# A change to a kernel

A Trainium2 kernel in raw Bass for eight cores. Each change is traced through the code before it is run; then its result is given, and at the end why.

## The inputs

From the reference program:

~~~python
D_MODEL = 1024
BATCH = 1
SEQ = 512
DEPTH = 2
N_EVEN = (DEPTH + 1) // 2
N_ODD = DEPTH // 2
D_FF = 2816
MIX_WIDTH = D_MODEL
ATTN_WIDTH = MIX_WIDTH // 2
DIFF_HEADS = 4
DIFF_HEAD_DIM = ATTN_WIDTH // (2 * DIFF_HEADS)
DIFF_V_DIM = 2 * DIFF_HEAD_DIM
POOL_WIDTH = MIX_WIDTH - ATTN_WIDTH
POOL_GROUPS = 4
POOL_GROUP_DIM = POOL_WIDTH // POOL_GROUPS
POOL_WINDOWS = (2, 4, 8, 16)
EVEN_IN = 3 * ATTN_WIDTH + POOL_WIDTH
CONV_WIDTH = 3
CONV_DIM = D_MODEL
Q_BLOCK = 128
EPS = 1e-6
kernel_name = "hybrid_diffattn_pool_shortconv_macaron"
_drawn_inputs = setup_inputs
def setup_inputs(seed: int = 0) -> dict:
    key = jax.random.key(seed)
    ks = iter(jax.random.split(key, 32))
    f32 = jnp.float32
    def nrm(shape, fan_in):
        return jax.random.normal(next(ks), shape, f32) * (fan_in ** -0.5)
    def gain(shape):
        return jnp.ones(shape, f32) + 0.05 * jax.random.normal(next(ks), shape, f32)
    return {
        "x": jax.random.normal(next(ks), (BATCH, SEQ, D_MODEL), f32),
        "ffn1_norm": gain((DEPTH, D_MODEL)),
        "ffn1_w_gate": nrm((DEPTH, D_MODEL, D_FF), D_MODEL),
        "ffn1_w_up": nrm((DEPTH, D_MODEL, D_FF), D_MODEL),
        "ffn1_w_down": nrm((DEPTH, D_FF, D_MODEL), D_FF),
        "ffn2_norm": gain((DEPTH, D_MODEL)),
        "ffn2_w_gate": nrm((DEPTH, D_MODEL, D_FF), D_MODEL),
        "ffn2_w_up": nrm((DEPTH, D_MODEL, D_FF), D_MODEL),
        "ffn2_w_down": nrm((DEPTH, D_FF, D_MODEL), D_FF),
        "mix_norm": gain((DEPTH, D_MODEL)),
        "even_w_in": nrm((N_EVEN, D_MODEL, EVEN_IN), D_MODEL),
        "even_w_out": nrm((N_EVEN, MIX_WIDTH, D_MODEL), MIX_WIDTH),
        "q_gain": gain((N_EVEN, DIFF_HEAD_DIM)),
        "k_gain": gain((N_EVEN, DIFF_HEAD_DIM)),
        "subln_gain": gain((N_EVEN, DIFF_V_DIM)),
        "lambda_q1": 0.1 * jax.random.normal(next(ks), (N_EVEN, DIFF_HEAD_DIM), f32),
        "lambda_k1": 0.1 * jax.random.normal(next(ks), (N_EVEN, DIFF_HEAD_DIM), f32),
        "lambda_q2": 0.1 * jax.random.normal(next(ks), (N_EVEN, DIFF_HEAD_DIM), f32),
        "lambda_k2": 0.1 * jax.random.normal(next(ks), (N_EVEN, DIFF_HEAD_DIM), f32),
        "w_pool": nrm((N_EVEN, POOL_GROUPS, POOL_GROUP_DIM, POOL_GROUP_DIM), POOL_GROUP_DIM),
        "pool_scale": gain((N_EVEN, POOL_WIDTH)),
        "odd_w_in": nrm((N_ODD, D_MODEL, 3 * CONV_DIM), D_MODEL),
        "conv_w": nrm((N_ODD, CONV_WIDTH, CONV_DIM), CONV_WIDTH),
        "odd_w_out": nrm((N_ODD, CONV_DIM, D_MODEL), CONV_DIM),
    }
def setup_inputs(seed=0):
    import zlib
    import numpy as np
    out = dict(_drawn_inputs(seed))
    spreads = {}
    factors = {'lambda_k2': 3.644}
    for name, (base, spread) in spreads.items():
        noise = np.random.default_rng([zlib.crc32(name.encode()), seed]).standard_normal(out[name].shape)
        drawn = base * np.exp(spread * noise) if base else spread * noise
        out[name] = __import__('jax').numpy.asarray(drawn.astype(out[name].dtype))
    for name, factor in factors.items():
        out[name] = (out[name] * factor).astype(out[name].dtype)
    return out
~~~

## The kernel

This version passes the check below. Parts that the changes do not touch are left out, as marked.

~~~python
from contextlib import ExitStack
import numpy as np
from concourse import mybir
F32 = mybir.dt.float32
F32R = mybir.dt.float32r
ALU = mybir.AluOpType
ACT = mybir.ActivationFunctionType
AX_X = mybir.AxisListType.X
CORES = 8
P = 128
D = 1024
T = 512
FF = 2816
NB = D // P
TB = T // P
FT = FF // P
GROUPS = (4, 3, 3, 3, 3, 3, 3)
HEADS = 4
HD = 64
WINDOWS = (2, 4, 8, 16)
CONV = 3
EPS = 1e-6
X_BLOCKS = (0, 1, 2, 4, 6, 8)
LAM_INIT = 0.8 - 0.6
MASKED = -1e30
OWN = T // CORES
ROWS = OWN + CONV - 1
POOL_ROWS = ROWS + max(WINDOWS) - 1
UNIT = 8 * P
CHUNK = 512
HALVES = D // CHUNK
HALF_NB = NB // 2
CHUNKS = [(c, min(CHUNK, FF - c)) for c in range(0, FF, CHUNK)]
RAW = 20
GX_SLOTS = 8
X_SLOTS = 2
EXTRA = GX_SLOTS + X_SLOTS
SPLIT = 4
MORE_SPLIT = 3
LAG = 2
LEAD = 3
PAIR_LEAD = 5
LAST_LEAD = 7
FFN_UNITS = 3 * D * FF // (P * UNIT)
U_GU = [3 * sum(GROUPS[:q]) for q in range(len(GROUPS))]
U_DOWN = [u + 2 * tiles for u, tiles in zip(U_GU, GROUPS)]
U_K = FFN_UNITS
U_Q = U_K + 4
U_V = U_Q + 4
U_U = U_V + 4
U_EVEN_OUT = U_U + 4
U_FFN = [U_EVEN_OUT + 8, U_EVEN_OUT + 8 + FFN_UNITS]
U_ODD = U_FFN[1] + FFN_UNITS
U_ODD_OUT = U_ODD + 24
U_FFN.append(U_ODD_OUT + 8)
ODD_ORDER = (("c", 0), ("h", 0), ("c", 1), ("h", 1), ("b", 0), ("b", 1))
ODD_END = {which: U_ODD + 4 * (i + 1) for i, which in enumerate(ODD_ORDER)}
ODD_END["c", 0] += 2
UNITS = U_FFN[2] + FFN_UNITS
FFN_GU = 2 * NB * FF // UNIT
FFN_DOWN = FFN_UNITS - FFN_GU
FIRST_EXTRA = U_U + RAW
BEFORE_X = 10
FIRST_MORE = U_EVEN_OUT + 4
MORE_OVER_H = 2
WHOLE = {U_EVEN_OUT, U_EVEN_OUT + 1, U_FFN[0], U_FFN[0] + 4}
WHOLE |= {U_ODD + u for u in (9, 14)} | {U_ODD_OUT + u for u in (1, 5)}
WHOLE |= {U_FFN[2] + u for u in (1, 3, 4, 9, 17, 25, 33)}
N_NORMS = 6
COL_CONV = N_NORMS * NB
COL_PSCALE = COL_CONV + CONV * NB
COL_QGAIN = COL_PSCALE + HEADS
COL_KGAIN, COL_SUB, N_COLS = COL_QGAIN + 1, COL_QGAIN + 2, COL_QGAIN + 3
# ... lines 74 to 80 stand in the diff
KV_BANK, Q_BANK, STAT_BANK, U_BANK = 0, 4, 5, 7
X_OWN_BANK = 6
KT_BANKS = (6, 7)
QT_BANK = 4
SCORE_BANK = 4
POOL_BANK = 7
WT_BANKS = (6, 6, 3, 3)
O_BANKS, OT_BANKS = (0, 2), (1, 3)
EVEN_OUT = ((0, 4), (0, 6), (1, 4), (0, 0), (1, 0), (0, 2), (1, 6), (1, 2))
PAIR_HEADS = 2
TURN_BANKS = (4, 5)
RES_BANKS = (6, 7)
ODD_BANKS = ((0, 1, 2), (6, 7, 3))
ZT_BANK, BT_BANK = 4, 5
FACTOR_BANK = 3
def tile_bank(t):
    return (*GATE_BANKS, DOWN_BANKS[0])[t] if t <= FIRST_TILES else GATE_BANKS[(t - FIRST_TILES - 1) % 2]
def tile_end(t, u, kinds):
    return u + kinds if t >= FIRST_TILES else len(FIRST_KS)
def down_order(tiles):
    early = range(len(DOWN_BANKS))
    return ([(m, k) for m in early for k in range(tiles - 1)] + [(m, tiles - 1) for m in early]
            + [(m, k) for m in range(len(DOWN_BANKS), NB) for k in range(tiles)])
def stream_plan():
    units = []
    def tile(name, layer, col):
        units.append([(name, layer, k, col, P) for k in range(NB)])
    def rows(name, layer, k, nk, col, width=CHUNK):
        units.append([(name, layer, k + j, col, width) for j in range(nk)])
    def chunk(name, layer, col, width=CHUNK, ks=(0, NB)):
        nk = UNIT // width
        for k in range(ks[0], ks[1], nk):
            rows(name, layer, k, nk, col, width)
    def ffn(which, layer):
        gate, up, down = (f"{which}_w_{kind}" for kind in ("gate", "up", "down"))
        for ks in ((0, HALF_NB), (HALF_NB, NB)):
            chunk(gate, layer, 0, CHUNK, ks)
            chunk(up, layer, 0, CHUNK, ks)
        for col, width in CHUNKS[1:]:
            chunk(gate, layer, col, width)
            chunk(up, layer, col, width)
        for n in range(HALVES):
            chunk(down, layer, n * CHUNK, CHUNK, (0, FT))
    def out_projection(name, order):
        for ks in order:
            for n in range(HALVES):
                chunk(name, 0, n * CHUNK, CHUNK, ks)
    for q, n in enumerate(GROUPS):
        first = sum(GROUPS[:q])
        if q == 0:
            for ks in FIRST_KS:
                units.append([(f"ffn1_w_{kind}", 0, k, t * P, P)
                              for k in ks for t in range(FIRST_TILES) for kind in ("gate", "up")])
        for t in range(max(first, FIRST_TILES), first + n):
            for kind in ("gate", "up"):
                tile(f"ffn1_w_{kind}", 0, t * P)
        tiles = [("ffn1_w_down", 0, first + k, m * P, P) for m, k in down_order(n)]
        for i in range(0, len(tiles), UNIT // P):
            units.append(tiles[i:i + UNIT // P])
    for col in (1, 0, 2, 3):
        chunk("even_w_in", 0, col * CHUNK)
    for n, k in EVEN_OUT:
        rows("even_w_out", 0, k, 2, n * CHUNK)
    ffn("ffn2", 0)
    ffn("ffn1", 1)
    for which, half in ODD_ORDER:
        col = "bch".index(which) * D + half * CHUNK
        if (which, half) == ("c", 0):
            for ks in ((0, HALF_NB), (HALF_NB, NB)):
                chunk("odd_w_in", 0, col, CHUNK, ks)
                chunk("odd_w_in", 0, col + D, CHUNK, ks)
        elif (which, half) != ("h", 0):
            chunk("odd_w_in", 0, col)
    out_projection("odd_w_out", ((0, HALF_NB), (HALF_NB, NB)))
    ffn("ffn2", 1)
    return units
def raw_slots():
    slots, uses, before = [], [], []
    last, count = {}, {}
    oldest = [u % RAW for u in sorted(range(FIRST_EXTRA, FIRST_EXTRA + RAW), key=lambda u: u + 3 * (u - RAW in WHOLE))]
    ring = []
    for i in range(GX_SLOTS // 2):
        ring += [RAW + 2 * i, RAW + 2 * i + 1, oldest[i]]
    ring += oldest[GX_SLOTS // 2:BEFORE_X] + [RAW + GX_SLOTS + i for i in range(X_SLOTS)] + oldest[BEFORE_X:]
    for u in range(UNITS):
        slot = u % RAW if u < FIRST_EXTRA else ring[(u - FIRST_EXTRA) % len(ring)]
        slots.append(slot)
        uses.append(count.get(slot, 0))
        before.append(last.get(slot))
        count[slot] = count.get(slot, 0) + 1
        last[slot] = u
    return slots, uses, before
def split_slots():
    slots, before, counts, last = [], [], [], {}
    count, first = 0, None
    for u in range(UNITS):
        if u in WHOLE:
            slots.append(None)
            before.append(None)
        else:
            if u < FIRST_MORE:
                slot = count % SPLIT
            else:
                first = count if first is None else first
                at = (count - first) % (SPLIT + MORE_SPLIT)
                slot = SPLIT + MORE_SPLIT - 1 - at if at < MORE_SPLIT else (first + at - MORE_SPLIT) % SPLIT
            slots.append(slot)
            before.append(last.get(slot))
            last[slot] = u
            count += 1
        counts.append(count)
    return slots, before, counts
def build(nc, x_in, stream, params, w_pool, lambdas, mask_in, windows_in, ident_in, pairs_in, halo_in, out):
    raw_slot, raw_use, slot_before = raw_slots()
    split_slot, split_before, split_count = split_slots()
    with ExitStack() as ctx:
        def sb(name, shape, dt=F32):
            return ctx.enter_context(nc.sbuf_tensor(name, shape, dt))
        def sem(name):
            return ctx.enter_context(nc.semaphore(name))
        with ExitStack() as later:
            def second_part(name, shape, dt=F32):
                return later.enter_context(nc.sbuf_tensor(name, shape, dt))
            raw_more = second_part("raw_more", [P, EXTRA, UNIT])
            split_more = second_part("split_more", [P, MORE_SPLIT, 2, UNIT], F32R)
        gx = sb("gx", [P, NB, 2, T], F32R)
        with ExitStack() as over_x:
            values = over_x.enter_context(nc.sbuf_tensor("values", [P, TB, T], F32))
            probs = over_x.enter_context(nc.sbuf_tensor("probs", [ROWS, 2, 2, T], F32))
        x = sb("x", [P, NB, T])
        with ExitStack() as over_h:
            def attention(name, shape):
                return over_h.enter_context(nc.sbuf_tensor(name, shape, F32))
            qk_tok = attention("qk_tok", [P, TB + 1, T])
            qk_square = attention("qk_square", [P, 2, T])
            qT = attention("qT", [P, HEADS, ROWS])
        h = sb("h", [P, GROUPS[0], 2, T], F32R)
        raw = sb("raw", [P, RAW, UNIT])
        whi = sb("whi", [P, SPLIT, UNIT], F32R)
        wlo = sb("wlo", [P, SPLIT, UNIT], F32R)
        with nc.sbuf_tensor("hs", [P, FT, 2, ROWS], F32R) as hs:
            pass
        with nc.sbuf_tensor("hs_pairs", [P, FT, 2, OWN], F32R) as hs_pairs:
            pass
        with nc.sbuf_tensor("kT", [P, HEADS, T], F32) as kT:
            pass
        R = sb("R", [P, T])
# ... lines 228 to 233 stand in the diff
        with nc.sbuf_tensor("wT", [P, HEADS, TB, ROWS], F32) as wT:
            pass
        gs = sb("gs", [P, NB, 2, ROWS], F32R)
        with nc.sbuf_tensor("pool_w", [P, HEADS, P], F32) as pool_w:
            pass
        ys = sb("ys", [P, NB, 2, ROWS], F32R)
        g32 = sb("g32", [P, NB, ROWS])
        x_tok = sb("x_tok", [ROWS, D])
        with ExitStack() as over_tok:
            over_tok.enter_context(nc.sbuf_tensor("other_tok", [P, 3, CHUNK], F32))
            gx_own = over_tok.enter_context(nc.sbuf_tensor("gx_own", [P, NB, 2, POOL_ROWS], F32R))
        act_tok = sb("act_tok", [P, 2, CHUNK])
        hid_tok = sb("hid_tok", [P, 2, CHUNK])
        square_tok = sb("square_tok", [P, 2, CHUNK])
        u_tok = hid_tok[0:POOL_ROWS, 0, :]
        mask = act_tok[0:ROWS, 0, :]
        windows = act_tok[0:POOL_ROWS, 1, 0:HEADS * ROWS].rearrange("p (a n) -> p a n", n=ROWS)
        pairs = sb("pairs", [P, OWN])
        repeat = sb("repeat", [OWN, P])
        ident = sb("ident", [P, P])
        ones = sb("ones", [P, P])
        halo = sb("halo", [P, 1])
        cols = sb("cols", [P, N_COLS])
        ms4, Rc = (sb(n, [P, TB]) for n in ("ms4", "Rc"))
        qk_ss, qk_ms, qk_rs = (sb(n, [P, TB + 1, 2 * HEADS]) for n in ("qk_ss", "qk_ms", "qk_rs"))
        o_ss, o_ms, o_rs = (sb(n, [ROWS, HEADS]) for n in ("o_ss", "o_ms", "o_rs"))
        ss, ms1, R2 = (sb(n, [ROWS, w]) for n, w in (("ss", 2), ("ms1", 1), ("R2", 1)))
        R2_pairs = sb("R2_pairs", [P, 1])
        warm = sb("warm", [P, 1])
        minus_half = sb("minus_half", [P, 2 * HEADS])
        mx, nbias, sums, rec = (sb(n, [ROWS, 2, 2]) for n in ("mx", "nbias", "sums", "rec"))
        lam_rows = sb("lam_rows", [ROWS, 4, HD])
        lam_prod = sb("lam_prod", [ROWS, 2, HD])
        lam_sum = sb("lam_sum", [ROWS, 2])
        lam_exp = sb("lam_exp", [ROWS, 2])
        lam_pair = sb("lam_pair", [ROWS, 2])
        sub_gain = sb("sub_gain", [P, 1])
        zb = sb("zb", [P, HALVES, HALF_NB, ROWS])
        ps = ctx.enter_context(nc.psum_tensor("ps", [P, 8, T], F32))
        raw_in = [sem(f"raw_in{i}") for i in range(RAW + EXTRA)]
        x_in_done = [sem(f"x_in{i}") for i in range(len(X_BLOCKS) - 1)]
        first_half, hi_first, lo_first = (sem(n) for n in ("first_half", "hi_first", "lo_first"))
        cols_in, consts_in, stored = (sem(n) for n in ("cols_in", "consts_in", "stored"))
        (consts, hi_done, lo_done, w_used, xhi_done, sq_done, acc_zero, sq_added, gx_ready,
         norm_spread, norm_ms, norm_root, norm_diagonal, norm_ps, norm_ready, gate_scaled, up_scaled,
         silu_done, h_new, hhi_done,
         h_ready, down_ps, x_new, gx_own_ready, kv_ps) = (sem(n) for n in (
             "consts hi_done lo_done w_used xhi_done sq_done acc_zero sq_added gx_ready "
             "norm_spread norm_ms norm_root norm_diagonal norm_ps norm_ready gate_scaled up_scaled "
             "silu_done h_new hhi_done "
             "h_ready down_ps x_new gx_own_ready kv_ps").split())
        (lam_sum_ready, lam_exp_ready, norm_stats, rc_ms, rc_ready, qk_squared, qk_summed, qk_factors,
         qk_normed, x_own_ps, x_own_ready, u_taken, kT_ps, kT_ready, qT_ps, qT_ready, v_ready,
         scores_ready, bias_ready, exp_done, probs_ready, wT_ps, wT_ready, o_ps, o_squared, o_summed, o_factors,
         o_normed, oT_ps, y_hi, y_ready, pooled_ps, pooled_ready, pool_ps, pool_scaled, pool_hi,
         pool_ready) = (sem(n) for n in (
             "lam_sum_ready lam_exp_ready norm_stats rc_ms rc_ready qk_squared qk_summed qk_factors "
             "qk_normed x_own_ps x_own_ready u_taken kT_ps kT_ready qT_ps qT_ready v_ready "
             "scores_ready bias_ready exp_done probs_ready wT_ps wT_ready o_ps o_squared o_summed o_factors "
             "o_normed oT_ps y_hi y_ready pooled_ps pooled_ready pool_ps pool_scaled pool_hi "
             "pool_ready").split())
        (tok_new, tok_squared, tok_norm, xT_ps, g32_new, ghi_done, gs_ready, tok_silu,
         hid_new, hidT_ps, hs_hi, hs_ready, c_taken, z_new, b_taken, zT_ps, bT_ps, z_taken, conv_new, conv_hi,
         conv_ready, factor_ps, factor_ready, pair_gate, pair_up, pair_ps, pair_silu, pair_new, pair_hi,
         pair_ready, pair_low, step, pool_step) = (sem(n) for n in (
             "tok_new tok_squared tok_norm xT_ps g32_new ghi_done gs_ready tok_silu "
             "hid_new hidT_ps hs_hi hs_ready c_taken z_new b_taken zT_ps bT_ps z_taken conv_new conv_hi "
             "conv_ready factor_ps factor_ready pair_gate pair_up pair_ps pair_silu pair_new pair_hi "
             "pair_ready pair_low step pool_step").split())
        def raw_unit(u):
            slot = raw_slot[u]
            return raw[:, slot, :] if slot < RAW else raw_more[:, slot - RAW, :]
        def split_unit(u):
            slot = split_slot[u]
            if slot < SPLIT:
                return whi[:, slot, :], wlo[:, slot, :]
            return split_more[:, slot - SPLIT, 0, :], split_more[:, slot - SPLIT, 1, :]
        def splittable(u, used):
            return u < UNITS and (split_before[u] is None or split_before[u] < used)
        def down_last(q, m):
            i = down_order(GROUPS[q]).index((m, GROUPS[q] - 1))
            return U_DOWN[q] + i // (UNIT // P), i % (UNIT // P) == UNIT // P - 1
        def down_count(q, m):
            blocks = [(g, b) for g in range(q + 1) for b in range(NB) if g < q or b <= m]
            return sum(not down_last(g, b)[1] for g, b in blocks)
        def hidden_count(f, c):
            return len(CHUNKS) * f + c + 1
        def up_end(f, c):
            return U_FFN[f] + sum(2 * NB * width // UNIT for _, width in CHUNKS[:c + 1])
        def gate_end(f, c):
            return up_end(f, c) - (NB * CHUNKS[c][1] // UNIT if c else HALF_NB * CHUNK // UNIT)
        def turn_end(s, n):
            if s in (0, 3):
                return (U_EVEN_OUT, U_ODD_OUT)[s // 3] + 6 + 2 * n
# ... lines 328 to 333 stand in the diff
        @block.sync
        def _(sp):
            def load(u):
                if slot_before[u] in WHOLE:
                    sp.wait_ge(w_used, slot_before[u] + 1)
                elif slot_before[u] is not None:
                    sp.wait_ge(lo_done, split_count[slot_before[u]])
                elif RAW <= raw_slot[u] < RAW + GX_SLOTS:
                    sp.wait_ge(w_used, U_V + (raw_slot[u] - RAW) // 2 + 1)
                elif raw_slot[u] == RAW + GX_SLOTS:
                    sp.wait_ge(o_ps, HEADS)
                sp.dma_start(raw_unit(u), stream[u]).then_inc(raw_in[raw_slot[u]], 16)
            def x_blocks(i):
                own = slice(X_BLOCKS[i], X_BLOCKS[i + 1])
                sp.dma_start(x[:, own, :], x_in[:, own, :]).then_inc(x_in_done[i], 16)
            sp.dma_start(raw_unit(0)[:, 0:CHUNK], stream[0, :, 0:CHUNK]).then_inc(first_half, 16)
            sp.dma_start(raw_unit(0)[:, CHUNK:], stream[0, :, CHUNK:]).then_inc(raw_in[raw_slot[0]], 16)
            x_blocks(1)
            for u in range(1, len(FIRST_KS)):
                load(u)
                x_blocks(u + 1)
            for dst, src in ((lam_rows[:, :, :], lambdas), (ident[:, :], ident_in), (mask, mask_in),
                             (windows, windows_in), (pool_w[:, :, :], w_pool), (halo[:, :], halo_in),
# ... lines 357 to 362 stand in the diff
                sp.dma_start(out[:, n * CHUNK:(n + 1) * CHUNK],
                             x_tok[0:OWN, n * CHUNK:(n + 1) * CHUNK]).then_inc(stored, 16)
            sp.wait_ge(stored, 16 * HALVES)
        N_CONSTS = 8 * 16
        @block.gpsimd
# ... lines 368 to 374 stand in the diff
                    pool.tensor_tensor(Rc[:, :], ms4[:, :], minus_half[:, 0:TB], ALU.pow).then_inc(norm_root, 1)
                pool.memset(acc[:, :], 0.0).then_inc(acc_zero, 1)
                pool.wait_ge(acc_zero, r + 1)
                for m in range(NB):
                    pool.wait_ge(sq_done, NB * r + m + 1)
                    pool.tensor_tensor(acc[:, :], acc[:, :], squares[:, m % 2, :],
                                       ALU.add).then_inc(sq_added, 1)
                    pool.wait_ge(sq_added, NB * r + m + 1)
            steps = [0]
            def then(instruction):
                steps[0] += 1
                instruction.then_inc(pool_step, 1)
                pool.wait_ge(pool_step, steps[0])
            def inverse_root(r, mean, total, count, power):
                then(pool.tensor_scalar(mean, total, 1.0 / count, EPS, ALU.mult, ALU.add))
                return pool.tensor_tensor(r, mean, power, ALU.pow)
            pool.wait_ge(rc_ms, 1)
            pool.tensor_tensor(Rc[:, :], ms4[:, :], minus_half[:, 0:TB], ALU.pow).then_inc(rc_ready, 1)
            for i in range(TB + 1):
                rows = P if i < TB else ROWS
                pool.wait_ge(qk_summed, i + 1)
                inverse_root(qk_rs[0:rows, i, :], qk_ms[0:rows, i, :], qk_ss[0:rows, i, :], HD,
                             minus_half[0:rows, :]).then_inc(qk_factors, 1)
            for i in range(HEADS // PAIR_HEADS):
                own = slice(i * PAIR_HEADS, (i + 1) * PAIR_HEADS)
                pool.wait_ge(o_summed, i + 1)
                inverse_root(o_rs[:, own], o_ms[:, own], o_ss[:, own], P,
                             minus_half[0:ROWS, 0:PAIR_HEADS]).then_inc(o_factors, 1)
            for s in range(len(TURN_NORM)):
                pool.wait_ge(tok_squared, 2 * s + 2)
                then(pool.tensor_tensor(ms1[:, :], ss[:, 0:1], ss[:, 1:2], ALU.add))
                inverse_root(R2[:, :], ms1[:, :], ms1[:, :], D, minus_half[0:ROWS, 0:1]).then_inc(tok_norm, 1)
        @block.tensor
        def _(pe):
            def wait_unit(u):
                if u in WHOLE:
                    pe.wait_ge(raw_in[raw_slot[u]], 16 * (raw_use[u] + 1))
                else:
                    pe.wait_ge(lo_done, split_count[u])
            def whole_product(dst, k, rows, u, i, width, begin, end):
                return pe.matmul(dst, g32[:, k, 0:rows], raw_unit(u)[:, i * width:(i + 1) * width], start=begin, stop=end)
            def tile_product(dst, u, i, moving_hi, moving_lo, begin, end):
                hi, lo = (w[:, i * P:(i + 1) * P] for w in split_unit(u))
                pe.matmul(dst, hi, moving_hi, start=begin, stop=False)
                pe.matmul(dst, hi, moving_lo, start=False, stop=False)
                return pe.matmul(dst, lo, moving_hi, start=False, stop=end)
            def row_product(dst, tokens_hi, tokens_lo, u, i, width, begin, end):
                hi, lo = (w[:, i * width:(i + 1) * width] for w in split_unit(u))
                pe.matmul(dst, tokens_hi, hi, start=begin, stop=False)
                pe.matmul(dst, tokens_hi, lo, start=False, stop=False)
                return pe.matmul(dst, tokens_lo, hi, start=False, stop=end)
            def pair_units(bank, tokens, u, ks, n_k, width=CHUNK):
                per_unit = UNIT // width
                dst = ps[:, bank, 0:width]
                for j, k in enumerate(range(*ks)):
                    if j % per_unit == 0:
                        wait_unit(u)
                    if u in WHOLE:
                        done = whole_product(ps[0:OWN, bank, 0:width], k, OWN, u, j % per_unit, width, False, False)
                    else:
                        hi, lo = (w[:, j % per_unit * width:(j % per_unit + 1) * width] for w in split_unit(u))
                        both = tokens[:, k, :, :].rearrange("p a n -> p (a n)")
                        pe.matmul(dst, both, hi, start=k == 0, stop=False)
                        done = pe.matmul(dst, both, lo, start=False, stop=k == n_k - 1)
                    if j % per_unit == per_unit - 1:
                        done.then_inc(w_used, 1)
                        u += 1
                return u
            def row_units(bank, tokens, u, ks, n_k, width=CHUNK, rows=ROWS, first_k=0, last_k=None):
                per_unit = UNIT // width
                last_k = n_k - 1 if last_k is None else last_k
                for j, k in enumerate(range(*ks)):
                    if j % per_unit == 0:
                        wait_unit(u)
                    dst, begin, end = ps[0:rows, bank, 0:width], k == first_k, k == last_k
                    if u in WHOLE:
                        done = whole_product(dst, k, rows, u, j % per_unit, width, begin, end)
                    else:
                        done = row_product(dst, tokens[:, k, 0, 0:rows], tokens[:, k, 1, 0:rows], u, j % per_unit,
                                           width, begin, end)
                    if j % per_unit == per_unit - 1:
                        done.then_inc(w_used, 1)
                        u += 1
                return u
            def square_sums(bank, signal):
                for tb in range(TB):
                    done = pe.matmul(ps[:, bank, tb:tb + 1], acc[:, tb * P:(tb + 1) * P], ones[:, 0:1],
                                     start=True, stop=True)
                done.then_inc(signal, 1)
            def first_tiles():
                banks = [tile_bank(t) + kind for t in range(FIRST_TILES) for kind in range(2)]
                hi, lo = split_unit(0)
                pe.wait_ge(hi_first, 1)
                pe.wait_ge(xhi_done, 1)
                for i, bank in enumerate(banks):
                    pe.matmul(ps[:, bank, :], hi[:, i * P:(i + 1) * P], gx[:, 0, 0, :], start=True, stop=False)
                pe.wait_ge(gx_ready, 1)
                for i, bank in enumerate(banks):
                    pe.matmul(ps[:, bank, :], hi[:, i * P:(i + 1) * P], gx[:, 0, 1, :], start=False, stop=False)
                pe.wait_ge(lo_first, 1)
                for i, bank in enumerate(banks):
                    pe.matmul(ps[:, bank, :], lo[:, i * P:(i + 1) * P], gx[:, 0, 0, :], start=False, stop=False)
                for u, ks in enumerate(FIRST_KS):
                    if u == len(FIRST_KS) - 1:
                        pe.wait_ge(sq_added, NB)
                        square_sums(SPREAD_BANK, norm_spread)
                    wait_unit(u)
                    for k in ks[u == 0:]:
                        pe.wait_ge(gx_ready, k + 1)
                        for i, bank in enumerate(banks):
                            done = tile_product(ps[:, bank, :], u, k % 2 * len(banks) + i,
                                                gx[:, k, 0, :], gx[:, k, 1, :], False, k == NB - 1)
                    done.then_inc(w_used, 1)
                pe.wait_ge(norm_diagonal, 1)
                pe.matmul(ps[:, SPREAD_BANK, :], ones[:, :], gbuf[:, :], start=True, stop=True).then_inc(norm_ps, 1)
            def gate_up(t, u):
                if t > FIRST_TILES:
                    pe.wait_ge(up_scaled, t - 1 if t > FIRST_TILES + 2 else t - FIRST_TILES)
                for kind in range(2):
                    wait_unit(u + kind)
                    for k in range(NB):
                        done = tile_product(ps[:, tile_bank(t) + kind, :], u + kind, k,
                                            gx[:, k, 0, :], gx[:, k, 1, :], k == 0, k == NB - 1)
                    done.then_inc(w_used, 1)
            def down(q, u0):
                tiles, per_unit = GROUPS[q], UNIT // P
                if q == 0:
                    pe.wait_ge(up_scaled, FIRST_TILES + 1)
                for i, (m, k) in enumerate(down_order(tiles)):
                    tile = NB * q + m
                    if k == 0 and tile >= len(DOWN_BANKS):
                        pe.wait_ge(x_new, tile - len(DOWN_BANKS) + 1)
                    if i % per_unit == 0:
                        wait_unit(u0 + i // per_unit)
                    if m == 0:
                        pe.wait_ge(h_ready, sum(GROUPS[:q]) + k + 1)
                    done = tile_product(ps[:, DOWN_BANKS[tile % len(DOWN_BANKS)], :], u0 + i // per_unit, i % per_unit,
                                        h[:, k, 0, :], h[:, k, 1, :], k == 0, k == tiles - 1)
                    if i % per_unit == per_unit - 1:
# ... lines 514 to 522 stand in the diff
                    if q or t >= FIRST_TILES:
                        gate_up(sum(GROUPS[:q]) + t, U_GU[q] + 2 * t)
                down(q, U_DOWN[q])
            def all_tokens(u0, j):
                wait_unit(u0 + j)
                ks = (2 * j, 2 * j + 1)
                if j < NB // 2 - 1:
                    order = [(k, tb) for k in ks for tb in range(TB)]
                else:
                    order = [(k, tb) for tb in range(TB) for k in ks]
                pe.wait_ge(gx_ready, NB + ks[1] + 1)
                for k, tb in order:
                    own = slice(tb * P, (tb + 1) * P)
                    done = row_product(ps[:, KV_BANK + tb, :], gx[:, k, 0, own], gx[:, k, 1, own],
                                       u0 + j, k - ks[0], CHUNK, k == 0, k == NB - 1)
                    if k == NB - 1 and tb < TB - 1:
                        done.then_inc(kv_ps, 1)
                done.then_inc(w_used, 1)
            pe.wait_ge(up_scaled, FT)
            for j in range(4):
                if j == 2:
                    pe.wait_ge(x_new, len(GROUPS) * NB)
                    pe.wait_ge(sq_added, 2 * NB)
                    square_sums(STAT_BANK, norm_stats)
                all_tokens(U_K, j)
            row_units(Q_BANK, gx, U_Q, (0, NB), NB)
            pe.wait_ge(consts_in, N_CONSTS)
            for m in range(NB):
                done = pe.transpose(ps[0:ROWS, X_OWN_BANK + m // HALF_NB, m % HALF_NB * P:(m % HALF_NB + 1) * P],
                                    x[:, m, 0:ROWS], ident[:, :])
            done.then_inc(x_own_ps, 1)
            pe.wait_ge(gx_own_ready, 1)
            pe.wait_ge(qk_squared, TB)
            all_tokens(U_V, 0)
            def scores(hd):
                if hd:
                    pe.wait_ge(exp_done, hd)
                for c in range(2):
                    part = slice(c * HD, (c + 1) * HD)
                    done = pe.matmul(ps[0:ROWS, SCORE_BANK + c, :], qT[part, hd, :], kT[part, hd, :],
                                     start=True, stop=True)
                done.then_inc(scores_ready, 1)
            def transpose_weights(hd):
                pe.wait_ge(probs_ready, hd + 1)
                if hd:
                    pe.wait_ge(wT_ready, hd)
                for kb in range(TB):
                    done = pe.transpose(ps[:, WT_BANKS[hd], kb * ROWS:(kb + 1) * ROWS],
                                        probs[:, hd % 2, 0, kb * P:(kb + 1) * P], ident[0:ROWS, 0:ROWS])
                done.then_inc(wT_ps, 1)
            def weigh_values(hd):
                pe.wait_ge(wT_ready, hd + 1)
                for kb in range(TB):
                    done = pe.matmul(ps[0:ROWS, O_BANKS[hd // PAIR_HEADS], hd * P:(hd + 1) * P], wT[:, hd, kb, :],
                                     values[:, kb, hd * P:(hd + 1) * P], start=kb == 0, stop=kb == TB - 1)
                done.then_inc(o_ps, 1)
            pe.wait_ge(x_own_ready, 2)
            for tb in range(TB):
                pe.wait_ge(qk_normed, tb + 1)
                if tb >= 2:
                    pe.wait_ge(kT_ready, tb - 1)
                for hd in range(HEADS):
                    done = pe.transpose(ps[:, KT_BANKS[tb % 2], hd * P:(hd + 1) * P],
                                        qk_tok[:, tb, hd * P:(hd + 1) * P], ident[:, :])
                done.then_inc(kT_ps, 1)
            pe.wait_ge(qk_normed, TB + 1)
            for hd in range(HEADS):
                done = pe.transpose(ps[:, QT_BANK, hd * ROWS:(hd + 1) * ROWS],
                                    qk_tok[0:ROWS, TB, hd * P:(hd + 1) * P], ident[0:ROWS, 0:ROWS])
            done.then_inc(qT_ps, 1)
            all_tokens(U_V, 1)
            pe.wait_ge(kT_ready, TB)
            pe.wait_ge(qT_ready, 1)
            pe.wait_ge(rc_ms, 1)
            scores(0)
            all_tokens(U_V, 2)
            scores(1)
            transpose_weights(0)
            all_tokens(U_V, 3)
            scores(2)
# ... lines 603 to 759 left out
        def _(act):
            rounded = [0]
            def ahead(used, before=UNITS):
                while rounded[0] < before and splittable(rounded[0], used):
# ... lines 764 to 768 left out
                    if split_before[u] is not None:
                        act.wait_ge(w_used, split_before[u] + 1)
# ... lines 771 to 783 left out
            act.wait_ge(consts, 1)
            act.activation(warm[:, :], ones[:, 0:1], ACT.Silu)
# ... lines 786 to 838 left out
            act.wait_ge(w_used, U_Q)
# ... lines 840 to 842 left out
            act.wait_ge(w_used, U_V)
# ... lines 844 to 891 left out
            for tb in range(TB):
                if tb < TB - 1:
                    act.wait_ge(kv_ps, TB - 1 + tb + 1)
                else:
                    act.wait_ge(w_used, U_U)
# ... lines 897 to 901 left out
            act.wait_ge(w_used, U_U + 4)
# ... lines 903 to 945 left out
            def ffn(f, s):
                for c, (_, width) in enumerate(CHUNKS):
                    ahead(gate_end(f, c) - LAG)
                    act.wait_ge(w_used, gate_end(f, c))
# ... lines 950 to 961 left out
            def last_ffn():
# ... lines 963 to 974 left out
                for c, (_, width) in enumerate(CHUNKS):
                    for kind, (end, dst, taken) in enumerate(((gate_end(2, c), act_tok, pair_gate),
# ... lines 977 to 982 left out
                        act.wait_ge(w_used, end)
# ... lines 984 to 996 left out
                for n in range(HALVES):
                    end = turn_end(4, n)
                    ahead(end - LAG)
                    act.wait_ge(w_used, end)
# ... lines 1001 to 1011 left out
            def take_c(half, end):
                ahead(end - LAG)
                act.wait_ge(w_used, end)
# ... lines 1015 to 1017 left out
            def take_b(half, end):
                ahead(end - LAG)
                act.wait_ge(w_used, end)
# ... lines 1021 to 1043 left out
        def _(dve):
# ... lines 1045 to 1086 left out
            dve.tensor_scalar(ms4[:, :], ps[:, SPREAD_BANK, 0:TB], 1.0 / D, EPS, ALU.mult,
# ... lines 1088 to 1094 left out
            dve.tensor_copy(R[:, :], ps[:, SPREAD_BANK, :]).then_inc(norm_ready, 1)
            dve.wait_ge(norm_ready, 1)
            def hidden(t, slot, u):
                bank = tile_bank(t)
                ahead(tile_end(t, u, 1) - LAG)
                dve.wait_ge(w_used, tile_end(t, u, 1))
                dve.tensor_tensor(gbuf[:, :], ps[:, bank, :], R[:, :], ALU.mult).then_inc(gate_scaled, 1)
                ahead(tile_end(t, u, 2) - LAG)
                dve.wait_ge(w_used, tile_end(t, u, 2))
# ... lines 1104 to 1113 left out
            for q, tiles in enumerate(GROUPS):
                for t in range(tiles):
                    hidden(sum(GROUPS[:q]) + t, t, U_GU[q] + 2 * t)
                for m in range(NB):
                    unit, ends = down_last(q, m)
                    ahead(unit + 1 - LAG)
                    if ends:
                        dve.wait_ge(w_used, unit + 1)
# ... lines 1122 to 1226 left out
            def residual(s, n, coefficient):
                lead(turn_end(s, n))
                dve.wait_ge(w_used, turn_end(s, n))
# ... lines 1230 to 1259 left out
            def ffn(f, s):
                dve.wait_ge(tok_norm, s + 1)
                for c, (_, width) in enumerate(CHUNKS):
# ... lines 1263 to 1267 left out
                    dve.wait_ge(w_used, up_end(f, c))
# ... lines 1269 to 1277 left out
            def last_ffn():
# ... lines 1279 to 1300 left out
                for n in range(HALVES):
                    half = slice(n * CHUNK, (n + 1) * CHUNK)
                    dve.wait_ge(w_used, turn_end(4, n))
# ... lines 1304 to 1313 left out
            def gate_h(half, end):
                lead(end)
                dve.wait_ge(w_used, end)
# ... lines 1317 to 1366 left out
        for name, layer, k, col, width in blocks:
# ... lines 1368 to 1414 left out
~~~

## The check

Each version is built for the chip and then run in the instruction-level simulator with its race detector on. The run must end, and the outputs must be finite and agree with the reference within bounds. A version can fail by a data race, a semaphore race, a deadlock, NaN or inf, wrong values, a read of memory that it has not written, or a refusal by the build. The simulator fills memory that was never written with NaN and refuses most reads of bytes that still belong to an earlier tile.

## Change 1, to the kernel above

~~~diff
--- before.py
+++ after.py
@@ -74,7 +74,8 @@
 TURN_NORM = (2, 3, 4, 5)
 FIRST_TILES = 2
 FIRST_KS = ((0, 1), (2, 3), (4, 5), (6, 7))
-WARM = 14
+WARM = 12
+PACED_FROM = 8
 GATE_BANKS = (0, 2)
 DOWN_BANKS = (4, 5, 6, 7)
 SPREAD_BANK = 7
@@ -228,6 +229,8 @@
         acc = sb("acc", [P, T])
         gbuf = sb("gbuf", [P, T])
         ubuf = sb("ubuf", [P, T])
+        with nc.sbuf_tensor("warm_ones", [P, 2 * P], F32R) as warm_ones:
+            pass
         squares = sb("squares", [P, 2, T])
         with nc.sbuf_tensor("gs_pairs", [P, NB, 2, OWN], F32R) as gs_pairs:
             pass
@@ -328,6 +331,8 @@
             return U_FFN[{1: 0, 2: 1, 4: 2}[s]] + FFN_GU + (n + 1) * FFN_DOWN // HALVES
         def xT(n):
             return ps[:, TURN_BANKS[n], 0:HALF_NB * ROWS].rearrange("p (k n) -> p k n", n=ROWS)
+        def paced_after(u):
+            return (2 * (u - PACED_FROM) + 2) // 3 + 2 if u >= PACED_FROM else 0
         def spread(columns, width):
             return columns.unsqueeze(2).to_broadcast([P, columns.shape[1], width])
         block = ctx.enter_context(nc.Block())
@@ -357,6 +362,8 @@
                              (pairs[:, :], pairs_in[:, 0:OWN]), (repeat[:, :], pairs_in[0:OWN, OWN:])):
                 sp.dma_start(dst, src).then_inc(consts_in, 16)
             for u in range(4, UNITS):
+                if u < RAW and paced_after(u) > 0:
+                    sp.wait_ge(w_used, paced_after(u))
                 load(u)
             for n in range(HALVES):
                 sp.wait_ge(tok_new, 2 * 4 + n + 1)
@@ -368,7 +375,8 @@
         def _(pool):
             pool.memset(ones[:, :], 1.0).then_inc(consts, 1)
             pool.memset(minus_half[:, :], -0.5).then_inc(consts, 1)
-            pool.wait_ge(consts, 2)
+            pool.memset(warm_ones[:, :], 1.0).then_inc(consts, 1)
+            pool.wait_ge(consts, 3)
             for r in range(2):
                 if r:
                     pool.wait_ge(norm_ms, 1)
@@ -514,9 +522,15 @@
                         done.then_inc(w_used, 1)
                     elif k == tiles - 1:
                         done.then_inc(down_ps, 1)
-            pe.wait_ge(consts, 1)
-            for _ in range(WARM):
-                pe.matmul(ps[:, SPREAD_BANK, 0:P], ones[:, :], ones[:, :], start=True, stop=True)
+            pe.wait_ge(consts, 3)
+            for width in (2 * ROWS, ROWS, 2 * P, 2 * ROWS):
+                for i in range(WARM):
+                    pe.matmul(ps[:, SPREAD_BANK, 0:width], warm_ones[:, i % 2 * P:i % 2 * P + P],
+                              warm_ones[:, 0:width], start=True, stop=True)
+            for i in range(WARM):
+                width = ROWS if i % 2 else 2 * ROWS
+                pe.matmul(ps[:, SPREAD_BANK, 0:width], warm_ones[:, i % 2 * P:i % 2 * P + P],
+                          warm_ones[:, 0:width], start=True, stop=True)
             first_tiles()
             for q, tiles in enumerate(GROUPS):
                 for t in range(tiles):
~~~

### Trace

1. The diff, hunk by hunk.
   - Constants: `WARM` goes from 14 to 12, and `PACED_FROM = 8` is new.
   - SBUF: `warm_ones`, [P, 256] F32R, is opened and closed immediately before `squares` is allocated.
   - Helper: `paced_after(u)` is a pure Python count.
   - SP: the load loop waits on `w_used` for some units below `RAW` = 20.
   - Pool: a third memset, into `warm_ones`, increments `consts`, and Pool's own wait becomes 3.
   - PE: the wait on `consts` goes from 1 to 3, and the 14 fp32 warm matmuls become 60 F32R matmuls into bank 7 (`SPREAD_BANK`) that read `warm_ones`.

2. The pacing, by hand. `paced_after(u)` is 0 for u = 4..7. For u = 8 it is (0+2)//3+2 = 2, for u = 9 it is 4//3+2 = 3, for u = 12 it is 10//3+2 = 5, and for u = 19 it is 24//3+2 = 10. From u = 20 the guard `u < RAW` is false. Each required count p is below u, so units 0..p-1 were issued earlier on the same SP queue.

3. Could the pacing close a cycle? The x blocks 1 to 4 and the constants are issued by SP before the loop, so no early input sits behind the new wait. The splitters matter next. `ahead(used)` takes u while `split_before[u] < used`, and with four split slots that means u up to used+3.
   - For tile 3, `hidden` calls `ahead(7 - 2)` with used = 5, reaching u = 8, whose load needs `w_used` 2.
   - With used = 6 it reaches u = 9, which needs 3.
   - Near the end, used = 16 reaches u = 19, which needs 10.

   In each case the demanded count is smaller than `used`, and the units that PE needs to reach it lie earlier in the split order. `w_used` is incremented by PE in unit order. These lines show no cycle, so a deadlock does not follow.

4. `consts`. Pool alone increments it: `ones`, then `minus_half`, then `warm_ones`, giving 1, 2, 3. PE waits for all three, so `ones` and `warm_ones` are both written before PE reads either. ACT still has `act.wait_ge(consts, 1)` before reading `ones[:, 0:1]`; the first memset is the one it needs, as before, and the added increment comes behind the second on the same queue. No other engine was added as an incrementer.

5. The warm matmuls. ROWS = 64+2 = 66. The widths are 132, 66, 256 and 132, twelve matmuls each, and then twelve alternating 132 and 66: 60 in all.
   - The stationary slice is columns 0:128 or 128:256, inside 256 columns.
   - The moving slice is at most 0:256.
   - The output is at most 256 fp32, so it is inside one 2 KiB bank.
   - Both operands are F32R in SBUF, the output is PSUM, and Pool writes only SBUF.

   Every warm matmul has `start=True, stop=True`. Bank 7 is next written by PE itself in `square_sums`, also with `start=True`. The Trainium skill's PSUM page says that matmuls start and complete in program order, so the leftover warm values do not reach a result. DVE reads bank 7 only for the norm, and PE fills the bank with `square_sums` (signalling `norm_spread`) and the `norm_ps` product after warming. That closes the bank.

6. Space and placement of `warm_ones`. It takes 256*4 = 1024 bytes per partition. The `with ...: pass` releases it, and the next line allocates `squares`, [P, 2, T], which is 2*512*4 = 4096 bytes. Peak space does not grow, because the next tensor is larger and starts where the released one started. The consequence is an alias: `warm_ones` covers the first 1024 bytes of `squares`, that is `squares[:, 0, 0:256]`. This is the same idiom by which `gs_pairs` and `wT` share bytes with `gs`.

7. Who touches `squares[:, 0, :]` first? Pool's loop for r = 0, m = 0 does `pool.wait_ge(sq_done, 1)` and then adds `squares[:, 0, :]` into `acc`. So an engine other than Pool, ACT or DVE, writes slot 0 for block 0 and signals `sq_done`. The writing line is in the omitted parts and is unchanged by the diff.

8. Question: is that first write ordered after the 60 PE reads of `warm_ones`? An order would need a signal from PE, issued after the warm matmuls, that the writer waits for.
   - The warm matmuls carry no `then_inc`.
   - PE's first signal afterwards is `w_used` = 1, at the end of unit 0 in `first_tiles`.
   - That signal comes after `hi_first`, `xhi_done`, `lo_first`, and `gx_ready` 1 and 2.
   - `norm_spread` comes later still: PE waits `sq_added` >= NB first, so it depends on the squares and cannot order the first one.

   Only a wait on `w_used` >= 1 before the first square could help. The old kernel had no use for one there: its warm matmuls read `ones`, and nothing on PE reads `squares` at any time, since Pool is the visible consumer and `acc` feeds PE.

9. Could splitting supply that wait by accident? ACT waits `w_used` in `ahead` only when `split_before[u]` is not None. Units 0 to 3 take fresh slots; unit 4 is the first that waits, for `w_used` >= 1. The squares of x blocks 0 to 7 must all be summed before PE starts unit 3, and the natural trigger of block 0's square is the arrival of x block 0. An order through unit 4's split would need the writer to place that split ahead of its first square. No printed line shows that.

10. The other half of the alias: Pool's memset of `warm_ones` against the first square's write. Pool's own read of `squares` follows its memset in its queue, but the writer's order is a separate matter. The printed ACT wait stays at `consts` >= 1, which is met before the third memset. `acc_zero` comes after `consts` 3, but it would order only the memset and not PE's reads. So a write-write pair also appears unordered on the printed lines.

11. Effect on values: if the square lands during warming, PE multiplies squares instead of ones into bank 7, which is discarded. If the memset landed late, it would spoil `acc`; the memset is short and early, so that is unlikely. The likely symptom is the conflict itself rather than a wrong number.

12. Weighing. Pacing, semaphore counts, operand shapes, bank 7 and space all close. What stays open is the shared 1024 bytes: PE reads of `warm_ones` with no signal behind them, against the unchanged writer of `squares[:, 0, 0:256]`. A wait in the omitted lines might order it, but none printed does. The forecast is that the race detector reports an unordered access to these bytes.

Verdict before the run: it fails with a data race (chance of passing: 27 in 100).

### Result

The version was refused by the build.

~~~text
AssertionError: memset: ap has dtype dt.float32r, which MEMSET cannot write (the compiler back end fails NEFF generation with NCC_IXCG864, an ISA check); memset a float32 bitcast of the access pattern instead, ap.bitcast(dt.float32), which fills it with the constant's float32 bits (a float32r matmul truncates the low 12 mantissa bits of whatever the tile holds)
  line 1426, in kernel: build(nc, *args, out)
  line 374, in build: @block.gpsimd
  line 378, in _: pool.memset(warm_ones[:, :], 1.0).then_inc(consts, 1)
~~~

## Trying a fix

The message says that MEMSET cannot write an access pattern of dtype float32r, and its trace points at `pool.memset(warm_ones[:, :], 1.0)`, line 378 of the failing build. Change 1 allocates `warm_ones` as [P, 2 * P] in F32R and fills it with a memset under that dtype, so the build stops while the Pool block is traced. The two printed older memsets in the Pool preamble write `ones` and `minus_half`, both F32 by the default of `sb`, and `acc` is F32 too, so the slip stands nowhere else in print. A repair that keeps the memset can fill the same bytes through a float32 view. The memset is the place for it: the PE lines need F32R operands and stay unchanged, and 1.0 has no low mantissa bits that truncation could lose.

~~~diff
--- before.py
+++ after.py
@@ -376,5 +376,5 @@
             pool.memset(ones[:, :], 1.0).then_inc(consts, 1)
             pool.memset(minus_half[:, :], -0.5).then_inc(consts, 1)
-            pool.memset(warm_ones[:, :], 1.0).then_inc(consts, 1)
+            pool.memset(warm_ones[:, :].bitcast(F32), 1.0).then_inc(consts, 1)
             pool.wait_ge(consts, 3)
             for r in range(2):
~~~

The float32 view has the same shape and bytes, and `consts` still reaches 3, so this refusal should go. No space is added. The main risk is the fault that the refusal may have hidden: `warm_ones` shares 1024 bytes with `squares[:, 0, 0:256]`, and no printed signal orders the warm reads, or the memset, before the first square. A wait in the left-out lines may do so; without one a data race is reported. That weighs slightly more than a pass. Chance of passing: 42 in 100.

The patched version failed with a data race.

~~~text
RaceCondition: Single-core race (core 0)
WRITE(squares) without proper synchronization with prior op READ(warm_ones) which is PE instruction #28, but this WRITE is only synchronized with PE instructions through #0.
Prior Instruction I-845 :  PE Matmult out=[dt.float32@ps_set+3584:[[4096, 128], [1, 256]]] in=[dt.float32r@warm_ones_set:[[256, 128], [1, 256]], dt.float32r@warm_ones_set+128:[[256, 128], [1, 128]]] start_tensor_calc=True stop_tensor_calc=True tile_size=(128, 128) tile_position=(0, 0) 
Current Instruction I-4838 : ACT Activation out=[dt.float32@squares_set:[[1024, 128], [1, 512]]] in=[dt.float32@x_set:[[4096, 128], [1, 512]], 0, 1, 0] func=ActivationFunctionType.Square  update:S[sq_done]++1
~~~

### A second try, on top of the first

The first fault is gone: the memset builds, and the race that it hid now shows. The READ is PE instruction #28, I-845, a warm matmul of width 256 that reads `warm_ones` from element 128 and writes bank 7, at 3584. The WRITE is I-4838, an ACT Square of 512 elements into slot 0 of `squares`, signalling `sq_done`. Change 1 places `warm_ones` on the first 1024 bytes of `squares`. Steps 8 and 9 hold: PE signals nothing before that square, which is synchronized with PE only through #0. The repair can supply bytes whose next writer follows PE's signals. `gs` and its aliases serve attention and later phases, likely written only after such signals. A PE signal for ACT would instead hold the squares behind the warming.

~~~diff
--- before.py
+++ after.py
@@ -230,7 +230,7 @@
         gbuf = sb("gbuf", [P, T])
         ubuf = sb("ubuf", [P, T])
+        squares = sb("squares", [P, 2, T])
         with nc.sbuf_tensor("warm_ones", [P, 2 * P], F32R) as warm_ones:
             pass
-        squares = sb("squares", [P, 2, T])
         with nc.sbuf_tensor("gs_pairs", [P, NB, 2, OWN], F32R) as gs_pairs:
             pass
~~~

`warm_ones` now starts with `gs_pairs`, `wT` and `gs`; its 1024 bytes fit inside the 4224 of `gs`, so the peak does not grow. `wT` is likely first written after `wT_ps`, long after PE has signalled `w_used`, and PE's wait for `consts` 3 carries the memset's order along. `hs`, the longest early alias, ends at 11616 bytes, inside `squares`, short of `gs`. The remaining risk is an early writer in the left-out lines or another hidden fault, such as one in the pacing. Chance of passing: 86 in 100.

The patched version passed the check.

The run confirms the new placement with the bitcast and leaves both faults cured for the check; it was not run on a chip. Nothing of the change is given up and no order is added. The placement rested on a guess at the writers of `wT` and `gs`, whose lines are left out. "PE signals nothing before that square" says too much: the message shows only that this write does not wait for the warm reads. The pacing was not tested alone.

## Why change 1 failed

Two faults stood in the change. The rule of the first comes from the build's message: MEMSET cannot write float32r. The older memsets shown were protected by the default `dt=F32` of `sb`.

The second is a matter of shared bytes. A tensor placed on bytes that another tensor uses next needs its last accesses to each shared byte, reads and writes alike, ordered before that tensor's first write of that byte. Each engine runs its own instruction stream, and the Trainium skill's architecture page says that the streams synchronize only through semaphores. Here the readers are PE's warm matmuls and the writer is ACT. PE's wait for `consts` 3 orders Pool's fill before the reads, but nothing orders the reads before ACT's write. Before the change the warm matmuls read `ones`, which has bytes of its own, so the square needed no wait for PE.

On a chip. The build refuses this version, so no program exists and nothing reaches a chip.

The trace in hindsight. Step 5 went wrong. It tested the matmuls' operands ("Both operands are F32R in SBUF") and dismissed the memset with "Pool writes only SBUF", so memory was checked and dtype was not. Step 4 counted the memset's increment without testing its operand. Step 5 is also too wide where it says that DVE reads bank 7 only for the norm: `DOWN_BANKS` and `POOL_BANK`, for example, name bank 7 for later products, which come after the norm and do not touch the warm values. The clue was printed: the new memset is the only one shown that writes F32R.

Steps 6 to 9 found the second fault, which the run of the first try bore out once the build no longer stopped. Step 7 left the writer open between ACT and DVE; it is ACT. Step 12 was wrong only to leave these bytes as the one open point, so the verdict named a real race but not the failure that came first. In the patched version `warm_ones` starts where `gs_pairs`, `wT` and `gs` start, and the race detector accepted that. The pacing counts 2, 3, 5 and 10 and the 60 matmuls recount correctly.

To carry over. When a change adds a memset, check the dtype of the tensor it fills as well as its memory and size: the build refuses a float32r output, and a float32 bitcast of the access pattern is the accepted form. When the tensor shares its bytes with another, look also for what orders its last read and its last write before the other's first write.
